# A change to a kernel

A Trainium2 kernel in raw Bass. Each change is traced through the code before it is run; then its result is given, and at the end why.

## The inputs

From the reference program:

~~~python
D_MODEL = 1024
BATCH = 1
SEQ = 256
DEPTH = 1
MIX_WIDTH = D_MODEL
N_MLSTM_HEADS = 4
MLSTM_HEAD_DIM = 128
MLSTM_WIDTH = N_MLSTM_HEADS * MLSTM_HEAD_DIM
N_SB_HEADS = 8
SB_HEAD_DIM = 64
SB_WIDTH = N_SB_HEADS * SB_HEAD_DIM
CONV_WIDTH = 4
MLSTM_CHUNK = 128
SB_BLOCK = 128
PROJ_WIDTH = 4 * MLSTM_WIDTH + 2 * N_MLSTM_HEADS + 3 * SB_WIDTH
PROJ_SPLITS = (2 * MLSTM_WIDTH, 3 * MLSTM_WIDTH, 4 * MLSTM_WIDTH,
               4 * MLSTM_WIDTH + N_MLSTM_HEADS, 4 * MLSTM_WIDTH + 2 * N_MLSTM_HEADS)
MEM_TOKENS = 256
N_XATTN_HEADS = 4
XATTN_HEAD_DIM = D_MODEL // N_XATTN_HEADS
PEER_HEADS = 8
PEER_N_KEYS = 128
PEER_N_EXPERTS = PEER_N_KEYS * PEER_N_KEYS
PEER_TOPK = 16
PEER_QUERY_DIM = 256
PEER_HALF = PEER_QUERY_DIM // 2
PEER_CHUNK = 128
EPS = 1e-6
DEPTH_2 = 2
N_META = 16
D_CONV = 512
CONV_A_WIDTH = 3
DN_HEADS = 4
DN_HEAD_DIM = 128
DN_DIM = DN_HEADS * DN_HEAD_DIM
DN_CONV_WIDTH = 4
DN_CHUNK = 64
D_MIX = D_CONV + DN_DIM
SWA_HEADS = 16
SWA_KV_HEADS = 4
def setup_inputs(seed=0):
    out = dict(first_inputs(seed))
    for name, value in second_inputs(seed + 1).items():
        if name != "x":
            out[name + "_2"] = value
    return out
def setup_inputs(seed=0):
    import zlib
    import numpy as np
    out = dict(_drawn_inputs(seed))
    spreads = {}
    factors = {'conv_b': 2.932,
     'igate_b': 64.0,
     'mlstm_norm_g': 3.519,
     'sb_norm_g': 3.438,
     'xattn_norm_g': 8.0,
     'mem_norm_g': 8.0,
     'ffn_norm_g': 7.608,
     'dn_norm_w_2': 3.315,
     'swa_q_norm_w_2': 8.0,
     'swa_k_norm_w_2': 8.0,
     'swa_sinks_2': 8.0}
    for name, (base, spread) in spreads.items():
        noise = np.random.default_rng([zlib.crc32(name.encode()), seed]).standard_normal(out[name].shape)
        drawn = base * np.exp(spread * noise) if base else spread * noise
        out[name] = __import__('jax').numpy.asarray(drawn.astype(out[name].dtype))
    for name, factor in factors.items():
        out[name] = (out[name] * factor).astype(out[name].dtype)
    return out
~~~

## The kernel

This version passes the check below. Parts that the changes do not touch are left out, as marked.

~~~python
from contextlib import ExitStack
import numpy as np
import concourse.bass as bass
from concourse import mybir
F32 = mybir.dt.float32
F32R = mybir.dt.float32r
U32 = mybir.dt.uint32
ALU = mybir.AluOpType
ACT = mybir.ActivationFunctionType
AX = mybir.AxisListType
P = 128
T1 = 256
T2 = 272
D = 1024
NC = 8
EPS = 1e-6
NEG = -1.0e30
LOWEST = -3.0e38
NSLOT = 4
SLOTW = 2048
CHUNKS = [(0, 16), (16, 128), (144, 128)]
LEVELS = [1, 2, 4, 8, 16, 32, 64]
VEC = [("mix_g", 8), ("xat_g", 8), ("mem_g", 8), ("ffn_g", 8), ("fin_g", 8), ("conv_w", 32), ("conv_b", 8),
       ("ml_g", 4), ("sb_g", 4), ("an0", 8), ("an1", 8), ("fn0", 8), ("fn1", 8), ("conv_a", 12), ("dn_conv", 48),
       ("dn_g", 1), ("sq_g", 1), ("sk_g", 1), ("sinks", 16), ("fc0", 66), ("fc1", 66),
# ... lines 26 to 32 stand in the diff
        out[name] = (at, n)
        at += n
    return out, at
VCOL, NVEC = columns(VEC)
CCOL, NCON = columns(CON)
# ... lines 38 to 44 stand in the diff
        self.name, self.sem, self.n, self.items, self.seen = name, sem, 0, [], {}
    def wait(self, toks):
        for t in toks:
            if t is None:
                continue
            if isinstance(t, list):
                self.wait(t)
                continue
            sem, v = t
            if self.seen.get(sem.name, 0) < v:
                self.seen[sem.name] = v
                self.items.append(("wait", sem, v))
    def op(self, fn, *toks):
        self.wait(toks)
        self.n += 1
        self.items.append(("op", fn, self.sem, 1))
        return (self.sem, self.n)
    def quiet(self, fn):
        self.items.append(("op", fn, None, 0))
    def dma(self, fn, sem, *toks):
        self.wait(toks)
        self.items.append(("op", fn, sem, 16))
    def run(self, eng):
        for it in self.items:
            if it[0] == "wait":
                eng.wait_ge(it[1], it[2])
            else:
                ins = it[1](eng)
                if it[2] is not None:
                    ins.then_inc(it[2], it[3])
class Ring:
    def __init__(self, bufs):
        self.bufs, self.marks, self.busy, self.i = bufs, [[] for _ in bufs], [False] * len(bufs), 0
    def get(self):
        free = [(self.i + n) % len(self.bufs) for n in range(len(self.bufs))]
        free = [k for k in free if not self.busy[k]]
        assert free, "all buffers are in use"
        k = free[0]
        self.i = k + 1
        self.busy[k] = True
        return k, self.bufs[k], self.marks[k]
    def idle(self):
        return not all(self.busy)
    def free(self, k, *toks):
        self.busy[k] = False
        self.marks[k] = list(toks)
def interleave(gens, depth):
    live, todo = [], list(gens)
    while live or todo:
        if todo and len(live) < depth:
            live.append(todo.pop(0))
        for g in list(live):
            try:
                next(g)
            except StopIteration:
                live.remove(g)
def together(main, side, every):
    n, live = 0, True
    for _ in main:
        n += 1
        if live and n % every == 0:
            live = next(side, None) is not None
    for _ in side:
        pass
def pipelined(gens, depth):
    live, todo = [], list(gens)
    while live or todo:
        if todo and len(live) < depth:
            live.append(todo.pop(0))
        for g in list(live):
            try:
                next(g)
            except StopIteration:
                live.remove(g)
        yield
def build(nc, d):
    top = ExitStack()
    with top:
        def sbuf(ctx, name, shape, dt=F32):
            return ctx.enter_context(nc.sbuf_tensor(name, shape, dt))
        def sem(name):
            return top.enter_context(nc.semaphore(name))
        V = Queue("vector", sem("s_v"))
        A = Queue("scalar", sem("s_a"))
        G = Queue("gpsimd", sem("s_g"))
        PE = Queue("tensor", sem("s_pe"))
        SP = Queue("sync", None)
        def barrier():
            marks = [(q.sem, q.n) for q in (V, A, G, PE) if q.n]
            for q in (V, A, G, PE):
                q.wait(marks)
        con = sbuf(top, "con", [P, NCON])
        vec = sbuf(top, "vec", [P, NVEC])
        gates1 = sbuf(top, "gates1", [P, 8, 8])
        gates2 = sbuf(top, "gates2", [P, 8, 8])
        xT = sbuf(top, "xT", [P, NC, T2])
        XR = xT[:, :, 16:T2]
        sqT = sbuf(top, "sqT", [P, NC, T2])
        rsb = sbuf(top, "rsb", [P, T2])
        slabs = sbuf(top, "slabs", [P, NSLOT, SLOTW])
        first = top.enter_context(ExitStack())
        hT = sbuf(first, "hT", [P, NC, T1])
        banks = [top.enter_context(nc.psum_tensor(f"bank{i}", [P, 512], F32)) for i in range(8)]
        PM = Ring(banks[0:2])
        PA = Ring(banks[2:8])
        def C(name, lo=0, hi=None):
            at, n = CCOL[name]
            return con[:, at + lo:at + (n if hi is None else hi)]
        def vcol(name, i, np_=P):
            at, _ = VCOL[name]
            return vec[0:np_, at + i:at + i + 1]
        ident = C("ident")
        s_in = sem("s_in")
        s_x = sem("s_x")
        s_meta = sem("s_meta")
# ... lines 160 to 165 left out
        INP = (s_in, 64)
        XIN = (s_x, 16)
        slab_sem = [sem(f"s_slab{i}") for i in range(NSLOT)]
        order = [(name, i) for name, n, _, _, _ in STREAM for i in range(n)]
        place = {key: n for n, key in enumerate(order)}
        shape = {name: (kc, f) for name, _, kc, f, _ in STREAM}
# ... lines 172 to 175 left out
        def load_slabs(upto):
            while issued[0] < min(upto, len(order)):
# ... lines 178 to 185 left out
                SP.dma(go, slab_sem[s], released.get(n - NSLOT))
# ... lines 187 to 226 left out
        def mm(out, pairs, *toks, first=True, last=True):
            PE.wait(toks)
            n = len(pairs)
            for k, pr in enumerate(pairs):
                o = pr[2] if len(pr) > 2 else out
                def go(e, o=o, l=pr[0], r=pr[1], a=(first and k == 0), b=(last and k == n - 1)):
                    return e.matmul(o, l, r, start=a, stop=b, skip_group_check=True)
                if k < n - 1:
                    PE.quiet(go)
            return PE.op(go)
        def tr(out, in_, np_, *toks):
            return PE.op(lambda e: e.transpose(out, in_, ident[0:np_, 0:np_]), *toks)
        def act(out, in_, func, *toks, bias=0.0, scale=1.0, accum=None):
            def go(e):
                if accum is not None:
                    return e.activation(out, in_, func, bias=bias, scale=scale, accum_out=accum)
                return e.activation(out, in_, func, bias=bias, scale=scale)
            return A.op(go, *toks)
        def copyA(out, in_, *toks):
            return act(out, in_, ACT.Copy, *toks)
        def copyV(out, in_, *toks):
            return V.op(lambda e: e.tensor_copy(out, in_), *toks)
        def tt(out, a, b, op, *toks, q=None):
            return (q or V).op(lambda e: e.tensor_tensor(out, a, b, op), *toks)
        def ts(out, a, s1, op0, *toks, s2=None, op1=None):
            if op1 is None:
                return V.op(lambda e: e.tensor_scalar(out, a, s1, None, op0), *toks)
            return V.op(lambda e: e.tensor_scalar(out, a, s1, s2, op0, op1), *toks)
        def stt(out, a, s, b, op0, op1, *toks):
            return V.op(lambda e: e.scalar_tensor_tensor(out=out, in0=a, scalar=s, in1=b, op0=op0, op1=op1), *toks)
        def scan(out, a, b, op0, op1, *toks):
            return V.op(lambda e: e.tensor_tensor_scan(out, a, b, 0.0, op0, op1), *toks)
        def recip(out, in_, *toks):
            return V.op(lambda e: e.reciprocal(out, in_), *toks)
        def rmax(out, in_, *toks):
            return V.op(lambda e: e.reduce_max(out, in_, AX.X), *toks)
        def rsum(out, in_, *toks):
            return V.op(lambda e: e.reduce_sum(out, in_, AX.X), *toks)
# ... lines 265 to 272 left out
        def rstd(out, ms, *toks):
            t = act(out, ms, ACT.Sqrt, *toks, bias=C("eps")[0:out.shape[0], :])
            return recip(out, out, t)
# ... lines 276 to 279 left out
        def norm(src, dst, g, T, ready, dst_free=(), eps_bank=PA):
            k, b, fr = eps_bank.get()
            PE.wait([fr])
# ... lines 283 to 294 left out
        def split(dst, c, src, *toks):
            hi, lo = dst
            t = copyA(hi[:, c, :], src, *toks)
            return tt(lo[:, c, :], src, hi[:, c, :].bitcast(F32), ALU.subtract, t)
        def proj(name, i, rhs, T, ready, evac, PM=PM, keep=False):
            w, ab, wt = terms(name, i)
            kc, f = shape[name]
            n = f // P
            for j in range(n):
                k, b, fr = PM.get()
                each_c = isinstance(ready, list) and len(ready) == kc
                PE.wait([wt, fr] if each_c else [wt, ready, fr])
                for c in range(kc):
                    m = mm(b[:, 0:T], [(w[p][:, c, j * P:(j + 1) * P], rhs[q][:, c, 0:T]) for p, q in ab],
                           ready[c] if each_c else None, first=(c == 0), last=(c == kc - 1))
                if j == n - 1:
                    terms_done(name, i, m)
                t = evac(j, b, m)
                if t is not None or not keep:
                    PM.free(k, t)
                yield k
        def proj_tok(name, i, lhs, blocks, ready, evac):
            w, ab, wt = terms(name, i)
            kc, f = shape[name]
            for n, (s, ln) in enumerate(blocks):
                k, b, fr = PM.get()
                m = mm(b[0:ln, 0:f], [(lhs[q][:, c, s:s + ln], w[p][:, c, 0:f]) for c in range(kc) for p, q in ab],
                       wt, ready, fr)
                if n == len(blocks) - 1:
                    terms_done(name, i, m)
                PM.free(k, evac(n, b, m))
                yield k
# ... lines 327 to 336 left out
        def all_steps(*gens):
            for g in gens:
                yield from g
        def drain(g):
            for _ in g:
                pass
# ... lines 343 to 365 left out
        with ExitStack() as ph:
# ... lines 367 to 378 left out
            hm = norm(XR, hT, "mix_g", T1, XIN)
# ... lines 380 to 382 left out
            def conv_evac(base):
                def go(j, b, m):
                    c = base + j
                    k, i, fr = preR.get()
                    t0 = copyA(pre[:, i, 3:3 + T1], b[:, 0:T1], m, fr)
# ... lines 388 to 397 left out
            for i in range(4):
                drain(proj("w_in", i, h1, T1, hm, conv_evac(2 * i)))
            v_ready = [None] * 4
# ... lines 401 to 406 left out
            for i in range(2):
                drain(proj_tok("w_in", 4 + i, h1, TB, hm, v_evac(i)))
# ... lines 409 to 414 left out
            for i in range(2):
                drain(proj("w_in", 6 + i, h1, T1, hm, o_evac(2 * i)))
            k, b, fr = PA.get()
            m1 = mm(b[0:4, 0:T1], [(gates1[:, c, 0:4], hT[:, c, 0:T1]) for c in range(NC)], hm, INP, fr)
            m2 = mm(b[0:4, T1:2 * T1], [(gates1[:, c, 4:8], hT[:, c, 0:T1]) for c in range(NC)])
            li, lf, Bc, cc, tmp, MR = (rows[:, i, :] for i in range(6))
            mrow = rows[:, 6:8, :]
            t1 = ts(li, b[0:4, 0:T1], vcol("ib", 0, 4), ALU.add, m1, m2, INP)
            t2 = ts(tmp, b[0:4, T1:2 * T1], vcol("fb", 0, 4), ALU.add, m2)
# ... lines 424 to 438 left out
            def mlstm(h):
                kb, bb, frb = PA.get()
# ... lines 441 to 443 left out
                PE.wait([qk_ready[h], qk_ready[4 + h], frS])
# ... lines 445 to 448 left out
                t0 = stt(ea[:, 0:T1], bb[:, 0:T1], ccol[:, 0, h:h + 1], C("nmi", 0, T1), ALU.add, ALU.add, mb, c_ready, fre)
                yield
                t1 = stt(ea[:, T1:384], bb[:, P:T1], ccol[:, 1, h:h + 1], C("nmi", T1, 384), ALU.add, ALU.add, mb)
                yield
                kx, ex, frx = t384.get()
# ... lines 454 to 462 left out
                PE.wait([tp, v_ready, frN])
# ... lines 464 to 478 left out
                tq = act(ea[:, 0:T1], ex[:, 0:T1], ACT.Square, t, mN)
# ... lines 480 to 507 left out
            s_mem = sem("s_mem")
# ... lines 509 to 522 left out
            def stick(h):
                p, lo = h // 2, 64 * (h % 2)
                hi = lo + 64
                kS, S, frS = PA.get()
                PE.wait([s_ready[("q", p)], s_ready[("k", p)], frS])
# ... lines 528 to 538 left out
                PE.wait([t, frC])
# ... lines 540 to 548 left out
                PE.wait([t, [s_ready[("v", i)] for i in range(4)], frO])
# ... lines 550 to 561 left out
                kz, sq, frz = t384.get()
# ... lines 563 to 578 left out
            for i in range(4):
                drain(proj("w_out", i, [mixed], T1, mix_ready, ev(2 * i)))
            barrier()
        with ExitStack() as ph:
            qT = sbuf(ph, "qT", [P, 8, T1])
            oT = sbuf(ph, "oT", [P, 8, T1])
            eb = Ring([sbuf(ph, f"eb{i}", [P, T1]) for i in range(8)])
            pT = Ring([sbuf(ph, f"pT{i}", [P, 2, T1]) for i in range(4)])
            st = sbuf(ph, "st", [P, 8, 4])
            hm = norm(XR, hT, "xat_g", T1, xm)
            q_ready = [None] * 8
# ... lines 590 to 594 left out
            for i in range(4):
                drain(proj("wq", i, h1, T1, hm, q_evac(2 * i)))
            o_ready = [None] * 8
            def xhead(h):
# ... lines 599 to 621 left out
                PE.wait([frT])
# ... lines 623 to 626 left out
                kp, pt, frp = pT.get()
# ... lines 628 to 642 left out
            for i in range(4):
                drain(proj("wo", i, [oT], T1, o_ready, ev(2 * i)))
            barrier()
        mid.close()
        with ExitStack() as ph:
# ... lines 648 to 658 left out
            s2 = sbuf(ph, "s2", [P, 2, 256])
# ... lines 660 to 667 left out
            s_sub = sem("s_sub")
            A.dma(lambda e: e.dma_start(sub[:, :, :], d["subT"][:, :, :]), s_sub)
            hm = norm(XR, hT, "ffn_g", T1, xm)
# ... lines 671 to 729 left out
            for h in range(8):
# ... lines 731 to 735 left out
                drain(proj("pq", h, h1, T1, hm, qp_evac))
                k, b, fr = PA.get()
                PE.wait([fr, (s_sub, 16)])
# ... lines 739 to 747 left out
                if h == 0:
                    token_major()
                    drain(choose(0, 0))
            NU, NV_ = 8, 7
            GRP = 8
# ... lines 753 to 756 left out
            s_u = [sem(f"s_u{i}") for i in range(NU)]
            s_w = [sem(f"s_w{i}") for i in range(NV_)]
# ... lines 759 to 772 left out
            for q in range(2 * P + LAG):
                if q < 2 * P:
# ... lines 775 to 784 left out
                    if e_ % GRP == GRP - 1:
                        gs = slice(g * GRP, (g + 1) * GRP)
# ... lines 787 to 790 left out
                if q >= LAG:
# ... lines 792 to 799 left out
                    PE.wait([t, (s_w[k], vcnt[k])])
# ... lines 801 to 821 left out
        HH = [sbuf(top, f"hh{q}", [P, NC, T2], F32R) for q in range(2)]
        WHL = Ring([sbuf(top, f"whl{i}", [P, 2, SLOTW], F32R) for i in range(3)])
        AB = [HH[0], HH[1]]
# ... lines 825 to 828 left out
        def norm2(g, ready, free=None):
            k, b, fr = PA.get()
            PE.wait([fr])
# ... lines 832 to 846 left out
        def ffn(l, hm, after):
            with ExitStack() as ph:
# ... lines 849 to 855 left out
                def up_evac(c):
                    def go(j, b, m):
                        if j == 0:
                            k, s, fr = R4.get()
                            t0 = copyA(gp[:, s, 2:2 + T2], b[:, 0:T2], m, fr)
# ... lines 861 to 865 left out
                def gated(c):
                    k, s, t, b, m, kb = held[c]
# ... lines 868 to 872 left out
                for c in range(22):
# ... lines 874 to 878 left out
                    kb = next(steps)
                    held[c] += (kb,)
                    drain(steps)
# ... lines 882 to 884 left out
                for c in range(8):
                    name = f"dn{l}"
                    k, b, fr = PA.get()
                    for half in range(2):
                        w, ab, wt = terms(name, 2 * c + half)
                        pairs = [(w[p][:, q, :], actT[r][:, 11 * half + q, :]) for q in range(11) for p, r in ab]
                        PE.wait([wt, a_ready[11 * half:11 * half + 11], fr])
# ... lines 892 to 894 left out
                hm = norm2(after, out) if after else None
                barrier()
                return out, hm
        hm = norm2("an0", xm)
        with ExitStack() as ph:
# ... lines 900 to 933 left out
            def conv2_evac(base):
                def go(j, b, m):
                    c = base + j
                    k, i, fr = preR.get()
                    t0 = copyA(pre[:, i, 3:3 + T2], b[:, 0:T2], m, fr)
# ... lines 939 to 966 left out
            k2, b2, fr2 = PA.get()
            m1 = mm(b[0:4, 0:T2], [(gates2[:, c, 0:4], sqT[:, c, :]) for c in range(NC)], hm, fr)
            m2 = mm(b2[0:4, 0:T2], [(gates2[:, c, 4:8], sqT[:, c, :]) for c in range(NC)], fr2)
            hm = hm + [m2]
# ... lines 971 to 993 left out
            def unit(base, scale, q, sq):
                t = [act(sq[:, h, :], qkv[:, base + h, :], ACT.Square, qkv_ready[base + h]) for h in range(4)]
                yield
                kb, b, frb = PA.get()
# ... lines 998 to 1002 left out
                for h in range(4):
                    kb, b, frb = PA.get()
# ... lines 1005 to 1009 left out
            def chunk(ci, marks, tk, tv, tb):
# ... lines 1011 to 1015 left out
                X, XT = X4[:, 0, :, :], X4[:, 1, :, :]
# ... lines 1017 to 1028 left out
                kb, b, frb = PA.get()
                PE.wait([tk, frb])
                m = each([(qkv[:, 4 + h, w], kbt[:, h, w], b[0:ln, h * ln:h * ln + ln]) for h in range(4)])
                yield
                kb2, b2, frb2 = PA.get()
                PE.wait([qkv_ready[0:8], frb2])
                m2 = each([(qkv[:, 4 + h, w], qkv[:, h, w], b2[0:ln, h * ln:h * ln + ln]) for h in range(4)])
# ... lines 1036 to 1043 left out
                tg = {0: tt(Q4[:, 0, :, :], A4[:, :, :], wide(lv[0:ln, 0, 0:ln]), ALU.mult, ta_)}
# ... lines 1045 to 1048 left out
                kb, b, frb = PA.get()
                PE.wait([frb, t])
# ... lines 1051 to 1056 left out
                for l in nl[1:]:
                    kb, b, frb = PA.get()
                    PE.wait([frb, t, tg[l]])
# ... lines 1060 to 1069 left out
                    kb, b, frb = PA.get()
                    PE.wait([frb, ty])
                    m = each([(Y4[:, h, :], XT[:, h, :], b[0:ln, h * ln:h * ln + ln]) for h in range(4)])
                    if more:
                        kb2, b2, frb2 = PA.get()
                        PE.wait([frb2])
                        m2 = each([(XT[:, h, :], Y4[:, h, :], b2[0:ln, h * ln:h * ln + ln]) for h in range(4)])
                        m = m2
                        yield
                        t2 = tt(X, X, heads(b2), ALU.subtract, m2)
# ... lines 1080 to 1085 left out
                kb, b, frb = PA.get()
                PE.wait([frb, tv])
# ... lines 1088 to 1090 left out
                if ci < 2:
                    kb2, b2, frb2 = PA.get()
                    PE.wait([frb2])
# ... lines 1094 to 1103 left out
            def delta():
                yield from pipelined([unit(0, float(128 ** -0.5), 0, bbt), unit(4, 1.0, 1, kbe)], 2)
                tb, tx = [None] * 4, [None] * 4
                for h in range(4):
                    kb, b, frb = PA.get()
                    m = mm(b[:, 0:T2], [(C("sel", h * P, h * P + P)[0:4, :], bd)], td, frb)
                    yield
                    tb[h] = copyA(bbt[:, h, :], b[:, 0:T2], m)
                    tx[h] = act(ebT[:, h, :], b[:, 0:T2], ACT.Exp, tb[h])
                    PA.free(kb, tx[h])
                while qkv_ready[11] is None:
                    yield
                tk, tv = [None] * 4, [None] * 4
                for h in range(4):
                    kb, b, frb = PA.get()
                    m = mm(b[:, 0:T2], [(C("sel", h * P, h * P + P)[0:4, :], be)], tbeta, frb)
                    yield
                    tk[h] = tt(kbt[:, h, :], qkv[:, 4 + h, :], b[:, 0:T2], ALU.mult, m, qkv_ready[4 + h])
                    v_ = qkv[:, 8 + h, :]
                    tv[h] = tt(v_, v_, b[:, 0:T2], ALU.mult, qkv_ready[8 + h])
                    PA.free(kb, tv[h])
                tke = tt(kbe[:, :, :], kbt[:, :, :], ebT[:, :, :], ALU.mult, tk, tx, q=G)
                marks = {}
                yield from pipelined([chunk(ci, marks, tk, tv, tb) for ci in (1, 2, 0)], 3)
                qe = qkv[:, 0:4, :]
                tqe = tt(qe, qe, ebT[:, :, :], ALU.mult, [mk[3] for mk in marks.values()], q=G)
                tS, last_o, last_v = None, None, marks[2]
                for ci, (s, ln) in enumerate(CHUNKS):
                    w = slice(s, s + ln)
                    mk = marks[ci]
                    R = Vb[ci]
                    t = mk
                    if ci:
                        kb, b, frb = PA.get()
                        PE.wait([tS, tke, frb])
                        m = each([(kbe[:, h, w], St[:, h, :], b[0:ln, h * P:h * P + P]) for h in range(4)])
                        yield
                        t = tt(R, Vb[ci][:, :, :], b[0:ln, :].rearrange("p (h i) -> p h i", h=4), ALU.subtract, m, mk)
                        PA.free(kb, t)
                    kb, b, frb = PA.get()
                    PE.wait([t, mk, frb])
                    m = each([(XX[ci][:, 1, h, :], R[:, h, :], b[0:ln, h * P:h * P + P]) for h in range(4)])
                    yield
                    tv_ = copyA(Vn[0:ln, :, :], b[0:ln, :].rearrange("p (h i) -> p h i", h=4), m, last_v)
                    PA.free(kb, tv_)
                    yield
                    if ci < 2:
                        kc, bc, frc = PA.get()
                        PE.wait([tv_, frc, mk])
                        mS = each([(Kd[ci][:, h, :], Vn[0:ln, h, :], bc[:, h * P:h * P + P]) for h in range(4)])
                    kb, b, frb = PA.get()
                    PE.wait([tv_, tqe, frb, mk])
                    for h in range(4):
# ... lines 1157 to 1159 left out
                        m = mm(b[:, h * ln:h * ln + ln], pr)
                    last_v = m
                    yield
                    if ci == 0:
                        tS = copyV(St[:, :, :], bc[:, :].rearrange("p (h i) -> p h i", h=4), mS, marks[2])
                    elif ci == 1:
                        tS = [stt(St[:, h, :], St[:, h, :], ebT[:, h, s + ln - 1:s + ln], bc[:, h * P:h * P + P],
                                  ALU.mult, ALU.add, mS, m) for h in range(4)]
                    if ci < 2:
                        PA.free(kc, tS)
                    last_o = copyA(kbt[:, :, w], b[:, 0:4 * ln].rearrange("p (h i) -> p h i", h=4), m, tke)
                    PA.free(kb, last_o)
                    yield
                t = act(kbe[:, :, :], kbt[:, :, :], ACT.Square, last_o)
                yield
                kb, b, frb = PA.get()
                m = mm(b[0:4, 0:T2], [(C("selc", 4 * h, 4 * h + 4), kbe[:, h, :]) for h in range(4)], t, frb)
                yield
                r4 = nrm[:, 0, :]
                t = act(r4, b[0:4, 0:T2], ACT.Sqrt, m, bias=C("eps")[0:4, :], scale=1.0 / 128)
                yield
                t = recip(r4, r4, t)
                PA.free(kb, t)
                yield
                for h in range(4):
                    kb, b, frb = PA.get()
                    m = mm(b[:, 0:T2], [(C("sel", h * P, h * P + P)[0:4, :], r4)], t, frb)
                    yield
                    o_ = kbt[:, h, :]
                    u = stt(o_, o_, vcol("dn_g", 0), b[:, 0:T2], ALU.mult, ALU.mult, m)
                    PA.free(kb, u)
                    mix_ready[4 + h] = tt(mixed[:, 4 + h, :], o_, mixed[:, 4 + h, :], ALU.mult, u, z_ready[h])
            for i in range(4):
                drain(proj("w_in2", i, AB, T2, hm, conv2_evac(2 * i)))
            together(delta(),
                     all_steps(*[proj("w_in2", 4 + i, AB, T2, hm, conv2_evac(8 + 2 * i)) for i in range(2)],
                               *[proj("w_in2", 6 + i, AB, T2, hm, z_evac(2 * i)) for i in range(2)],
                               *[proj("w_in2", 8 + i, AB, T2, hm, gate_evac(2 * i)) for i in range(6)]), 3)
            done = (PE.sem, PE.n)
            mr = [split(AB, c, mixed[:, c, :], mix_ready[c], done) for c in range(NC)]
            xm = [None] * 8
            ev = add_x(T2, xm)
            for i in range(4):
                drain(proj("w_out2", i, AB, T2, mr, ev(2 * i)))
            hm = norm2("fn0", xm, mr)
            barrier()
        xm, hm = ffn(0, hm, "an1")
        with ExitStack() as ph:
            qT = sbuf(ph, "qT2", [P, 8, T2])
            kT = sbuf(ph, "kT2", [P, 4, T2])
# ... lines 1210 to 1307 stand in the diff
                drain(proj("so", i, AB, T2, mr, ev(2 * i)))
            hm = norm2("fn1", xm, mr)
            barrier()
        xm, _ = ffn(1, hm, None)
        s_out = sem("s_out")
        for c in range(NC):
            SP.dma(lambda e, c=c: e.dma_start(d["outT"][c * P:c * P + P, :], xT[:, c, 16:T2]), s_out, xm[c])
        SP.wait([(s_out, 16 * NC)])
        block = top.enter_context(nc.Block())
        @block.sync
        def _(e):
            SP.run(e)
        @block.vector
        def _(e):
            V.run(e)
        @block.scalar
        def _(e):
            A.run(e)
        @block.gpsimd
        def _(e):
            G.run(e)
        @block.tensor
        def _(e):
            PE.run(e)
def constants():
    c = np.zeros((P, NCON), np.float32)
    def put(name, a):
        at, n = CCOL[name]
        c[0:a.shape[0], at:at + n] = a
    i = np.arange(P)
    put("ident", np.eye(P))
    put("o1024", np.full((P, P), 1.0 / 1024))
    put("o128", np.full((P, P), 1.0 / 128))
    put("bd64", (i[:, None] // 64 == i[None, :] // 64) / 64.0)
    put("ltri", (i[:, None] >= i[None, :]) * 1.0)
    put("ones", np.ones((P, P)))
    z = np.zeros((P, P))
    inc = np.where(i[:, None] <= i[None, :], 0.0, NEG)
    stc = np.where(i[:, None] < i[None, :], 0.0, NEG)
    put("nmi", np.concatenate([inc, z, inc], 1))
    put("nms", np.concatenate([stc, z, stc], 1))
    put("iota", np.broadcast_to(np.arange(16.0), (P, 16)))
    sel = np.zeros((4, 4, P))
    for h in range(4):
        sel[h, h, :] = 1.0
    put("sel", sel.reshape(4, 512))
    lv = [((i[None, :] // (2 * q) == i[:, None] // (2 * q)) & (i[None, :] // q % 2 == 1) & (i[:, None] // q % 2 == 0)) * 1.0
          for q in LEVELS]
    put("lvl", np.concatenate(lv, 1))
    m16 = np.zeros((P, 16))
    cur = np.where(i[None, :] <= i[:, None], 0.0, NEG)
    prev = np.where(i[None, :] > i[:, None], 0.0, NEG)
    put("mb1", np.concatenate([m16, prev, cur], 1))
    put("mb0", np.concatenate([m16, cur], 1))
    put("mbm", cur[0:16, 0:16])
# ... lines 1363 to 1368 stand in the diff
def cols_of(a):
    a = a.reshape(a.shape[0] // P, P, -1)
    return a.transpose(1, 0, 2).reshape(P, -1)
def kernel(**inputs):
    import concourse.bacc as _bacc
    from concourse.bass_utils import run_bass_kernel_spmd as _run
# ... lines 1375 to 1380 stand in the diff
        vec[0:x.shape[0], at:at + n] = x
    for name, src in (("mix_g", "mix_norm_g"), ("xat_g", "xattn_norm_g"), ("mem_g", "mem_norm_g"), ("ffn_g", "ffn_norm_g"),
                      ("conv_b", "conv_b"), ("ml_g", "mlstm_norm_g"), ("sb_g", "sb_norm_g"), ("dn_g", "dn_norm_w_2")):
        put(name, cols_of(a[src][0]))
    put("fin_g", cols_of(a["final_norm_g"]))
    put("conv_w", cols_of(a["conv_w"][0].T))
    for l in range(2):
        put(f"an{l}", cols_of(a["attn_norm_w_2"][l]))
        put(f"fn{l}", cols_of(a["ffn_norm_w_2"][l]))
        put(f"fc{l}", cols_of(a["ffn_conv_w_2"][l].T))
    put("conv_a", cols_of(a["conv_a_w_2"][0].T))
    put("dn_conv", cols_of(a["dn_conv_w_2"][0].T))
    put("sq_g", cols_of(np.concatenate([a["swa_q_norm_w_2"][0]] * 2)))
    put("sk_g", cols_of(np.concatenate([a["swa_k_norm_w_2"][0]] * 2)))
    put("sinks", np.broadcast_to(a["swa_sinks_2"][0], (P, 16)))
    put("ib", a["igate_b"][0][:, None])
    put("fb", a["fgate_b"][0][:, None])
    put("alog", a["dn_a_log_2"][0][:, None])
    put("dtb", a["dn_dt_bias_2"][0][:, None])
    arr["vec"] = vec
    w = a["w_in"][0]
    arr["gates1"] = np.ascontiguousarray(w[:, 2048:2056].reshape(8, P, 8).transpose(1, 0, 2))
    w2 = a["mix_w_in_2"][0]
    arr["gates2"] = np.ascontiguousarray(w2[:, 3584:3592].reshape(8, P, 8).transpose(1, 0, 2))
    arr["xT"] = np.ascontiguousarray(a["x"][0].T)
    arr["memT"] = np.ascontiguousarray(a["mem"][0].T)
    arr["metaT"] = np.ascontiguousarray(a["meta_tokens_2"].T)
    arr["subT"] = np.ascontiguousarray(a["peer_subkeys"][0].reshape(16, P, P).transpose(2, 0, 1))
    arr["u"] = np.ascontiguousarray(a["peer_u"][0])
    arr["v"] = np.ascontiguousarray(a["peer_v"][0])
    def twice(x):
        return np.repeat(x.reshape(D, 4, 1, 64), 2, axis=2).reshape(D, 512)
    def paired(x):
        return x.reshape(D, 2, 22, P).transpose(0, 2, 1, 3).reshape(D, 5632)
    def by_chunk(x):
        return x[:, [0, 2, 1], :].reshape(D, 3, 4, P).transpose(0, 2, 1, 3).reshape(D, 1536)
    def by_halves(x):
        return x.reshape(2, 11 * P, 8, P).transpose(1, 2, 0, 3).reshape(11 * P, 2048)
    src = {"w_in": np.concatenate([w[:, :2048], w[:, 2056:]], 1), "wkv": a["xattn_wkv"][0], "w_out": a["w_out"][0],
           "wq": a["xattn_wq"][0], "wo": a["xattn_wo"][0], "pq": a["peer_wq"][0],
           "w_in2": np.concatenate([w2[:, 1536:3584], by_chunk(w2[:, 0:1536].reshape(D, 3, 512))], 1),
           "w_out2": a["mix_w_out_2"][0], "up0": paired(a["ffn_w_up_2"][0]), "dn0": by_halves(a["ffn_w_down_2"][0]),
           "sq": a["swa_wq_2"][0], "sk": twice(a["swa_wk_2"][0]), "sv": twice(a["swa_wv_2"][0]), "so": a["swa_wo_2"][0],
           "up1": paired(a["ffn_w_up_2"][1]), "dn1": by_halves(a["ffn_w_down_2"][1])}
    for name, n, kc, f, _ in STREAM:
        arr[name] = pack(src[name], n, kc, f)
    nc = _bacc.Bacc("TRN2", target_bir_lowering=False, num_devices=1)
    arrays, d = {}, {}
    for name, x in arr.items():
        arrays[f"in_{name}"] = x
        d[name] = nc.dram_tensor(f"in_{name}", x.shape, mybir.dt.from_np(x.dtype), kind="ExternalInput").ap()
# ... lines 1432 to 1434 left out
    return np.ascontiguousarray(r.results[0]["out_T"].T).reshape(1, T1, D)
~~~

## The check

Each version is built for the chip and then run in the instruction-level simulator with its race detector on. The run must end, and the outputs must be finite and agree with the reference within bounds. A version can fail by a data race, a semaphore race, a deadlock, NaN or inf, wrong values, a read of memory that it has not written, or a refusal by the build. The simulator fills memory that was never written with NaN and refuses most reads of bytes that still belong to an earlier tile.

## Change 1, to the kernel above

~~~diff
--- before.py
+++ after.py
@@ -26,7 +26,7 @@
        ("ib", 1), ("fb", 1), ("alog", 1), ("dtb", 1)]
 CON = [("ident", 128), ("o1024", 128), ("o128", 128), ("bd64", 128), ("ltri", 128), ("ones", 128),
        ("nmi", 384), ("nms", 384), ("iota", 16), ("sel", 512), ("lvl", 7 * 128), ("mb1", 272), ("mb0", 144),
-       ("mbm", 16), ("one272", 272), ("eps", 1), ("selc", 16)]
+       ("mbm", 16), ("one272", 272), ("eps", 1), ("selc", 16), ("selq", 128)]
 def columns(layout):
     at, out = 0, {}
     for name, n in layout:
@@ -38,7 +38,7 @@
 STREAM = [("w_in", 14, 8, 256, False), ("wkv", 8, 8, 256, False), ("w_out", 4, 8, 256, False),
           ("wq", 4, 8, 256, False), ("wo", 4, 8, 256, False), ("pq", 8, 8, 256, False),
           ("w_in2", 14, 8, 256, True), ("w_out2", 4, 8, 256, True), ("up0", 22, 8, 256, True), ("dn0", 16, 11, 128, True),
-          ("sv", 2, 8, 256, True), ("sk", 2, 8, 256, True), ("sq", 4, 8, 256, True), ("so", 4, 8, 256, True),
+          ("sk", 2, 8, 256, True), ("sq", 4, 8, 256, True), ("sv", 2, 8, 256, True), ("so", 4, 8, 256, True),
           ("up1", 22, 8, 256, True), ("dn1", 16, 11, 128, True)]
 class Queue:
     def __init__(self, name, sem):
@@ -1210,98 +1210,194 @@
             vt = sbuf(ph, "vt2", [P, 3, 512])
             oT = sqT
             gq = sbuf(ph, "gq", [P, 1])
-            tq = Ring([sbuf(ph, f"tw{i}", [P, T2]) for i in range(2)])
-            pb_ = Ring([sbuf(ph, f"pb{i}", [P, T2]) for i in range(7)])
-            pt_ = Ring([sbuf(ph, f"pt{i}", [P, 3, P]) for i in range(7)])
-            st = sbuf(ph, "st2", [P, 16, 3, 6])
+            tq = Ring([sbuf(ph, f"tw{i}", [P, T2]) for i in range(3)])
+            pb_ = Ring([sbuf(ph, f"pb{i}", [P, 2, T2]) for i in range(5)])
+            pt_ = Ring([sbuf(ph, f"pt{i}", [P, 6, P]) for i in range(5)])
+            st = sbuf(ph, "st2", [P, 8, 2, 7, 2])
+            p0 = sbuf(ph, "p0", [16, 16, 16])
+            pt0 = sbuf(ph, "ptm", [16, 16, 16])
+            st0 = sbuf(ph, "st0", [16, 6, 16])
+            nq = sbuf(ph, "nq", [16, T2])
+            nk_ = sbuf(ph, "nk", [4, T2])
+            selb = sbuf(ph, "selb", [16, 8 * P])
+            s_selb = sem("s_selb")
+            A.dma(lambda e: e.dma_start(selb[:, :], d["selb"][:, :]), s_selb)
             tg = ts(gq[:, :], vcol("sq_g", 0), 0.125, ALU.mult)
             q_ready, k_ready, v_ready = [None] * 8, [None] * 4, [None] * 6
-            def qk_evac(buf, base, gcol, mark):
+            def raw_evac(buf, base, row, n, sel, mark):
                 def go(j, b, m):
                     c = base + j
                     k, sq, fr = tq.get()
-                    t0 = copyV(buf[:, c, :], b[:, 0:T2], m)
+                    t0 = mark[c] = copyV(buf[:, c, :], b[:, 0:T2], m)
                     t = act(sq[:, :], b[:, 0:T2], ACT.Square, m, t0, fr)
-                    kb, b2, frb = PA.get()
-                    m2 = mm(b2[:, 0:T2], [(C("bd64"), sq[:, :])], t, frb)
-                    t2 = rstd(sq[:, :], b2[:, 0:T2], m2)
-                    PA.free(kb, t2)
-                    mark[c] = stt(buf[:, c, :], buf[:, c, :], gcol, sq[:, :], ALU.mult, ALU.mult, t2, t0, tg)
-                    tq.free(k, mark[c])
-                    return [t0, t]
+                    m2 = mm(row, [(sel(c), sq[:, :])], t, first=(c == 0), last=(c == n - 1))
+                    tq.free(k, m2)
+                    row_done[n] = m2
+                    return t
                 return go
+            row_done = {}
+            def scaled(buf, n, rows_, bank, back, gcol, mark, scale):
+                t = act(rows_, bank[1][0:rows_.shape[0], 0:T2], ACT.Sqrt, row_done[n],
+                        bias=C("eps")[0:rows_.shape[0], :], scale=scale)
+                PA.free(bank[0], t)
+                yield
+                t = recip(rows_, rows_, t)
+                yield
+                for c in range(n):
+                    kb, b, frb = PA.get()
+                    m = mm(b[:, 0:T2], [(back(c), rows_)], t, frb, (s_selb, 16))
+                    yield
+                    mark[c] = stt(buf[:, c, :], buf[:, c, :], gcol, b[:, 0:T2], ALU.mult, ALU.mult, m, mark[c], tg)
+                    PA.free(kb, mark[c])
             def v_evac2(half):
                 def go(n, b, m):
                     ln = CHUNKS[n][1]
                     v_ready[3 * half + n] = copyA(vt[0:ln, n, half * 256:half * 256 + 256], b[0:ln, 0:256], m)
                     return v_ready[3 * half + n]
                 return go
+            kbank, qbank = PA.get(), PA.get()
+            PE.wait([kbank[2], qbank[2]])
             for i in range(2):
-                drain(proj_tok("sv", i, AB, CHUNKS, hm, v_evac2(i)))
-            for i in range(2):
-                drain(proj("sk", i, AB, T2, hm, qk_evac(kT, 2 * i, vcol("sk_g", 0), k_ready)))
+                drain(proj("sk", i, AB, T2, hm,
+                           raw_evac(kT, 2 * i, kbank[1][0:4, 0:T2], 4, lambda c: C("selc", 4 * c, 4 * c + 4), k_ready)))
+            together(all_steps(*[proj("sq", i, AB, T2, hm,
+                                      raw_evac(qT, 2 * i, qbank[1][0:16, 0:T2], 8,
+                                               lambda c: C("selq", 16 * c, 16 * c + 16), q_ready)) for i in range(4)]),
+                     scaled(kT, 4, nk_[:, :], kbank, lambda c: C("sel", c * P, c * P + P)[0:4, :], vcol("sk_g", 0), k_ready,
+                            1.0 / 128), 1)
+            together(scaled(qT, 8, nq[:, :], qbank, lambda c: selb[:, c * P:c * P + P], gq[:, 0:1], q_ready, 1.0 / 64),
+                     all_steps(*[proj_tok("sv", i, AB, CHUNKS, hm, v_evac2(i)) for i in range(2)]), 1)
+            PB = Ring(banks)
+            PB.marks = PM.marks + PA.marks
             o_ready = {}
-            KEYS = [(16, [0], "mbm"), (144, [0, 1], "mb0"), (272, [0, 1, 2], "mb1")]
-            def attend(h, n):
-                c, lo, g = h // 2, 64 * (h % 2), h // 4
-                hi = lo + 64
-                s0, ln = CHUNKS[n]
+            sinks = vec[:, VCOL["sinks"][0]:VCOL["sinks"][0] + 16]
+            def meta():
+                sb = [PB.get(), PB.get()]
+                PE.wait([sb[0][2], sb[1][2], q_ready, k_ready])
+                ms = [None] * 2
+                for h in range(16):
+                    lo, c = 64 * (h % 2), h // 2
+                    ms[h % 2] = mm(sb[h % 2][1][0:16, 16 * c:16 * c + 16], [(qT[lo:lo + 64, h // 2, 0:16], kT[lo:lo + 64, h // 4, 0:16])])
+                yield
+                s = [st0[:, i, :] for i in range(6)]
+                def along(x):
+                    return x.unsqueeze(2).to_broadcast([16, 16, 16])
+                p4 = p0[:, :, :].rearrange("p (c i) j -> p c i j", i=2)
+                t = []
+                for i, (kb, b, _) in enumerate(sb):
+                    t.append(tt(p4[:, :, i, :], b[0:16, 0:128].rearrange("p (c j) -> p c j", c=8),
+                                C("mbm")[0:16, :].unsqueeze(1).to_broadcast([16, 8, 16]), ALU.add, ms[i]))
+                    PB.free(kb, t[i])
+                yield
+                t = rmax(s[0], p0[:, :, :], t)
+                t = tt(s[1], s[0], sinks[0:16, :], ALU.max, t)
+                yield
+                u = tt(s[2], sinks[0:16, :], s[1], ALU.subtract, t)
+                t = tt(p0[:, :, :], p0[:, :, :], along(s[1]), ALU.subtract, t)
+                yield
+                u = act(s[2], s[2], ACT.Exp, u)
+                t = act(p0[:, :, :], p0[:, :, :], ACT.Exp, t)
+                yield
+                t = rsum(s[3], p0[:, :, :], t)
+                t = tt(s[4], s[3], s[2], ALU.add, t, u)
+                yield
+                t = recip(s[5], s[4], t)
+                yield
+                t = tt(p0[:, :, :], p0[:, :, :], along(s[5]), ALU.mult, t)
+                yield
+                kb, b, frb = PB.get()
+                PE.wait([frb, t])
+                for h in range(16):
+                    m = tr(b[0:16, 16 * h:16 * h + 16], p0[:, h, :], 16)
+                yield
+                t = copyA(pt0[:, :, :], b[0:16, 0:256].rearrange("p (h j) -> p h j", h=16), m)
+                PB.free(kb, t)
+                yield
+                kb, b, frb = PB.get()
+                PE.wait([frb, t, v_ready])
+                for h in range(16):
+                    g = h // 4
+                    m = mm(b[:, 16 * h:16 * h + 16], [(vt[0:16, 0, g * P:g * P + P], pt0[:, h, :])])
+                yield
+                v4 = b[:, 0:256].rearrange("p (c i t) -> p c i t", c=8, i=2)
+                for i in range(2):
+                    lo = 64 * i
+                    t = copyA(oT[lo:lo + 64, :, 0:16], v4[lo:lo + 64, :, i, :], m)
+                PB.free(kb, t)
+                for c in range(8):
+                    o_ready[(c, 0)] = t
+            KEYS = {1: (144, [1], "mb0"), 2: (272, [1, 2], "mb1")}
+            def pair(c, n):
+                g = c // 2
+                s0 = CHUNKS[n][0]
                 nk, parts, mask = KEYS[n]
-                s = st[0:ln, h, n, :]
-                snk = vcol("sinks", h, ln)
-                while q_ready[c] is None:
-                    yield
-                kb, b, frb = PA.get()
-                m = mm(b[0:ln, 0:nk], [(qT[lo:hi, c, s0:s0 + ln], kT[lo:hi, g, 0:nk])], q_ready[c], k_ready[g], frb)
-                yield
+                s = [st[:, c, n - 1, i, :] for i in range(7)]
+                snk = sinks[:, 2 * c:2 * c + 2]
                 kp, p, frp = pb_.get()
-                t = tt(p[0:ln, 0:nk], b[0:ln, 0:nk], C(mask)[0:ln, :], ALU.add, m, frp)
-                PA.free(kb, t)
-                yield
-                t = rmax(s[:, 0:1], p[0:ln, 0:nk], t)
-                yield
-                t = ts(s[:, 1:2], s[:, 0:1], snk, ALU.max, t, s2=-1.0, op1=ALU.mult)
-                yield
-                t1 = act(s[:, 2:3], snk, ACT.Exp, t, bias=s[:, 1:2])
-                yield
-                t2 = act(p[0:ln, 0:nk], p[0:ln, 0:nk], ACT.Exp, t, bias=s[:, 1:2], accum=s[:, 3:4])
-                yield
-                t = tt(s[:, 4:5], s[:, 2:3], s[:, 3:4], ALU.add, t1, t2)
-                yield
-                t = recip(s[:, 5:6], s[:, 4:5], t)
-                yield
-                t = ts(p[0:ln, 0:nk], p[0:ln, 0:nk], s[:, 5:6], ALU.mult, t)
-                yield
-                kt, bt, frt = PA.get()
-                for q in parts:
-                    a, kl = CHUNKS[q]
-                    m = tr(bt[0:kl, q * P:q * P + ln], p[0:ln, a:a + kl], ln, t, frt)
-                pb_.free(kp, m)
+                sb = []
+                for i in range(2):
+                    lo = 64 * i
+                    kb, b, frb = PB.get()
+                    m = mm(b[:, 0:nk], [(qT[lo:lo + 64, c, s0:s0 + P], kT[lo:lo + 64, g, 0:nk])], q_ready[c], k_ready[g], frb)
+                    sb.append((kb, b, m))
+                yield
+                t = []
+                for i, (kb, b, m) in enumerate(sb):
+                    t.append(tt(p[:, i, 0:nk], b[:, 0:nk], C(mask), ALU.add, m, frp))
+                    PB.free(kb, t[i])
+                yield
+                t = rmax(s[0], p[:, :, 0:nk], t)
+                yield
+                t = tt(s[1], s[0], snk, ALU.max, t)
+                u = tt(s[2], snk, s[1], ALU.subtract, t)
+                t = ts(s[1], s[1], -1.0, ALU.mult, t)
+                yield
+                t = [act(p[:, i, 0:nk], p[:, i, 0:nk], ACT.Exp, t, bias=s[1][:, i:i + 1], accum=s[4][:, i:i + 1])
+                     for i in range(2)]
+                t.append(act(s[3], s[2], ACT.Exp, u))
+                yield
+                t = tt(s[5], s[3], s[4], ALU.add, t)
+                t = recip(s[6], s[5], t)
+                yield
+                t = tt(p[:, :, 0:nk], p[:, :, 0:nk], s[6].unsqueeze(2).to_broadcast([P, 2, nk]), ALU.mult, t)
+                yield
+                km, bm, frm = PB.get()
+                kt, bt, frt = PB.get()
+                PE.wait([t, frm, frt])
+                np_ = len(parts)
+                for i in range(2):
+                    for q in parts:
+                        a = CHUNKS[q][0]
+                        at = (np_ * i + q - 1) * P
+                        m = tr(bt[:, at:at + P], p[:, i, a:a + P], P)
+                for i in range(2):
+                    m2 = tr(bm[0:16, i * P:i * P + P], p[:, i, 0:16], P)
+                pb_.free(kp, m2)
+                yield
                 kx, pt, frx = pt_.get()
-                t = copyA(pt[0:16, 0, 0:ln], bt[0:16, 0:ln], m, frx)
-                yield
-                tt_ = t
-                if len(parts) > 1:
-                    src = bt[:, P:P * len(parts)].rearrange("p (q i) -> p q i", i=P)
-                    tt_ = copyA(pt[:, 1:len(parts), :], src, m, frx)
-                PA.free(kt, t, tt_)
-                yield
-                ko, bo, fro = PA.get()
-                m = mm(bo[:, 0:ln], [(vt[0:CHUNKS[q][1], q, g * P:g * P + P], pt[0:CHUNKS[q][1], q, 0:ln]) for q in parts],
-                       t, tt_, v_ready, fro)
+                t = copyA(pt[:, 0:2 * np_, :].rearrange("p a i -> p (a i)"), bt[:, 0:2 * np_ * P], m, frx)
+                PB.free(kt, t)
+                t2 = copyV(pt[0:16, 4:6, :].rearrange("p a i -> p (a i)"), bm[0:16, 0:2 * P], m2, frx)
+                PB.free(km, t2)
+                yield
+                ko, bo, fro = PB.get()
+                PE.wait([t, t2, v_ready, fro])
+                gs = slice(g * P, g * P + P)
+                for i in range(2):
+                    m = mm(bo[:, i * P:i * P + P],
+                           [(vt[:, q, gs], pt[:, np_ * i + q - 1, :]) for q in parts] + [(vt[0:16, 0, gs], pt[0:16, 4 + i, :])])
                 pt_.free(kx, m)
                 yield
-                t = copyV(oT[lo:hi, c, s0:s0 + ln], bo[lo:hi, 0:ln], m)
-                PA.free(ko, t)
-                yield
-                o_ready[(h, n)] = t
-            qside = all_steps(*[proj("sq", i, AB, T2, hm, qk_evac(qT, 2 * i, gq[:, 0:1], q_ready)) for i in range(4)])
-            next(qside)
-            next(qside)
-            together(pipelined([attend(h, n) for h in range(16) for n in range(3)], 5), qside, 8)
+                cp = copyA if n == 2 else copyV
+                for i in range(2):
+                    lo = 64 * i
+                    t = cp(oT[lo:lo + 64, c, s0:s0 + P], bo[lo:lo + 64, i * P:i * P + P], m)
+                PB.free(ko, t)
+                o_ready[(c, n)] = t
+            drain(pipelined([meta()] + [pair(c, n) for c in range(8) for n in (1, 2)], 3))
+            PM.marks, PA.marks = PB.marks[0:2], PB.marks[2:8]
             done = (PE.sem, PE.n)
-            mr = [split(AB, c, oT[:, c, :], [o_ready[(2 * c + i, n)] for i in range(2) for n in range(3)], done)
-                  for c in range(NC)]
+            mr = [split(AB, c, oT[:, c, :], [o_ready[(c, n)] for n in range(3)], done) for c in range(NC)]
             xm = [None] * 8
             ev = add_x(T2, xm)
             for i in range(4):
@@ -1363,6 +1459,10 @@
     put("one272", np.ones((P, 272)))
     put("eps", np.full((P, 1), EPS))
     put("selc", np.broadcast_to(np.eye(4).reshape(1, 16), (P, 16)))
+    sq = np.zeros((P, 8, 16))
+    for q in range(8):
+        sq[0:64, q, 2 * q] = sq[64:P, q, 2 * q + 1] = 1.0
+    put("selq", sq.reshape(P, 128))
     return c
 def pack(w, n, kc, f):
     return np.ascontiguousarray(w.reshape(kc, P, n, f).transpose(2, 1, 0, 3).reshape(n, P, kc * f))
@@ -1375,6 +1475,10 @@
     a = {k: np.asarray(v) for k, v in inputs.items()}
     arr = {}
     arr["con"] = constants()
+    sb = np.zeros((16, 8, 2, 64), np.float32)
+    for h in range(16):
+        sb[h, h // 2, h % 2, :] = 1.0
+    arr["selb"] = sb.reshape(16, 1024)
     vec = np.zeros((P, NVEC), np.float32)
     def put(name, x):
         at, n = VCOL[name]
~~~

### Trace

1. Hunks in order.
 - `CON` gains `selq` (128 columns).
 - `STREAM` reorders slabs to sk, sq, sv.
 - The attention phase gets new rings `tq` (3), `pb_` (5 of [P,2,272]) and `pt_` (5 of [P,6,128]), plus `st`, `p0`, `pt0`, `st0`, `nq`, `nk_`, `selb` and semaphore `s_selb`.
 - `qk_evac` becomes `raw_evac` plus `scaled`, with row sums in the held banks `kbank` and `qbank`.
 - A ring `PB` covers all eight banks; `attend` becomes `meta` plus `pair`.
 - The host side fills `selq` and `selb`.

2. Space. `con` is 3809 floats, 15236 B. With `vec` 1340, gates 512, `xT` and `sqT` 17408, `rsb` 1088, `slabs` 32768, `HH` 17408 and `WHL` 49152, the top level is 134912 B. The phase holds `qT` 8704, `kT` 4352, `vt` 6144, `tq` 3264, `pb_` 10880, `pt_` 15360, `st` 896, `p0` and `pt0` 2048, `st0` 384, `nq` and `nk_` 2176, `selb` 4096: about 58.3 KB. The sum is near 193 KB, below the 208 KiB the Trainium skill's SBUF page calls usable. Buffers in left-out lines cannot be added, but about 19 KB remains.

3. Slab order. Is consumption in stream order? `sk` 0,1 is drained first, then `sq` 0..3 as main of `together`, then `sv` 0,1 as side of the second `together`. That matches the new `STREAM`. `pack` and `src` are keyed by name, so the host data follows. The body of `load_slabs` is partly left out, but its order is the one printed.

4. `raw_evac`, first trip: sk, i=0, j=0, c=0. `copyV` to `kT[:,0,:]` waits m; Square reads the same bank after t0, so ACT and DVE never share it. Then `m2 = mm(row, [(sel(c), sq)], t, first=True, last=False)` writes `kbank[0:4,0:272]`. Trips c=1,2 pass first=False; c=3 ends the group. Could another start clear these bits? The bank is busy in `PA`, so `get` cannot return it. For q, c=0..7 accumulate in `qbank` alone. The first write waits `kbank[2], qbank[2]`.
 `tq.free(k, m2)` orders reuse of `sq` behind PE, and the returned t, which waited t0, releases the `PM` bank.

5. Values of the row sums. `selc` columns 4c..4c+4 hold unit row c, so row c sums 128 partitions. `twice` repeats each k head, and 1/128 therefore gives the mean over 64. `selq[0:64,q,2q]` and `[64:,q,2q+1]` put the halves in rows 2c and 2c+1, scaled by 1/64. Going back, `sel[h,h,:]` broadcasts row c to 128 partitions; `selb[h, h//2, h%2, :]` gives each half its row. Both agree.

6. `scaled` inside `together`. It yields None, so `live = next(side, None) is not None` turns False after one step. Are the remaining steps lost? `for _ in side: pass` runs them. So Sqrt of the k rows is issued after the first sq step and the rest follow the sq projections. `row_done[4]` exists by then, and `row_done[8]` exists before the second `together`. In that one the side yields integers and continues. `k_ready` and `q_ready` are final before attention is traced.

7. `selb`. The DMA on the scalar queue follows `ffn`'s barrier; PE waits `(s_selb, 16)`, the full count, before the first multiply. `arr["selb"]` feeds `d["selb"]`. Every byte of [16,1024] is loaded.

8. `PB`. Is any bank still held when it is made? `scaled` freed both row banks and all projections are drained; `PB.marks = PM.marks + PA.marks` follows the order banks[0:2], banks[2:8]. Afterwards the marks go back by the same split. Depth 3 with at most two banks per generator uses six of eight, so the assertion cannot fire.

9. `meta`. Heads alternate K rows 0:64 and 64:128. The Trainium skill's PSUM page warns that different row tiles must not write one bank at once; `sb[h % 2]` gives each its own bank. ms[0] comes from h=14 and ms[1] from h=15, each last in its bank. Column 16c within 128, then `p4[:, :, i, :]`, puts head 2c+i at index h. Softmax with max over sinks, exp, sum plus sink term and reciprocal passes a token at every step. Transposes fill 256 columns; products fill 256 columns of `[128,16]`; the copies take rows lo of both parities into `oT[..., 0:16]`. The second token covers the first copy, since the same in-order engine increments the count.

10. `pair`, first trip c=0, n=1. nk=144, mask `mb0`, parts [1]. Two score banks serve the two row tiles. p is masked after frp, and `rmax` yields [P,2]. Then `u = tt(s[2], snk, s[1], ...)` and `t = ts(s[1], s[1], -1.0, ...)` run back to back. Does the second overwrite `s[1]` before u has read it? No wait names u. Both are on VectorE, a strict FIFO queue, and the skill's Vector page says the next op starts after the pipe empties, adding that one not held may start earlier; its stale cases are read-after-write. Here the earlier op reads and the later writes elements only after its own pass through the pipe, so on a chip the read likely leads. This looks safe, though no semaphore closes it.

11. Continuing: Exp of both halves waits the negated maximum, with accumulators in separate columns of s[4]. s[5], s[6] and the broadcast multiply carry tokens. `at=(np_*i+q-1)*P` gives 0,128 for n=1 and 0..384 for n=2, so one bank. `bm[0:16, 0:256]` takes the meta keys. `copyA` fills `pt[:,0:2*np_]`, `copyV` fills `pt[0:16,4:6]`; the reads use exactly those. The unused slots 2..3 for n=1 are not read.

12. Output product. Each i accumulates parts of K=128, then K=16 with `vt[0:16,0,gs]`. The second group's start clears bits in the bank, but group i=0 is already complete, and the clear keeps data. Last trip c=7, n=2: g=3, gs 384:512, s0=144, nk=272, `mb1` 272 wide; all in range. `oT` rows lo receive bo rows lo, valid because v is doubled.

13. Ring reuse and the end. The sixth `pb_` user waits PE's m2 and the sixth `pt_` user waits the last product. `o_ready` has n=0,1,2 for every c, and `split` waits these and `done`. All tokens name operations already traced, so no wait cycle arises. `unsqueeze` and `to_broadcast` stride-zero reads are ordinary access patterns on one partition range.

14. Weighing: no certain fault was found. The riskiest new access is the overwrite of `s[1]` by `ts` behind u, with only the in-order Vector queue and no wait between them; the next is the held row banks, closed by `kbank, qbank = PA.get(), PA.get()` with the wait on their marks. If a failure appears, a race on `s[1]` is the likeliest. The forecast is a pass.

Verdict before the run: it passes the check (chance of passing: 79 in 100).

### Result

The version passed the check.

## Why change 1 passed

A near version failed with a data race:

~~~text
PsumBankConflict: PSUM bank conflict (core 0): PE WRITE(bank0) and the earlier PE WRITE(bank0) both use PSUM bank 0, partitions 0-31, and nothing orders them: the earlier instruction is PE instruction #4698 and engine PE is only synchronized with PE instructions through #4697. PSUM collision: two Tensor Engine matmuls from different row tiles (stationary operands at SBUF partitions 0 and 64, tiling mode 64x32) write the same PSUM bank quadrant (partitions 0-15 and 0-15) without ordering. The PE array runs different row tiles of one tiling mode concurrently; on trn2 this is NRT error 1004 (PSUM_COLLISION) at 4 or more fp32 columns per matmul and silently wrong sums at 1-2 columns.
[cut]
~~~

From that version to this one:

~~~diff
--- before.py
+++ after.py
@@ -1273,16 +1273,20 @@
             sinks = vec[:, VCOL["sinks"][0]:VCOL["sinks"][0] + 16]
             def meta():
-                kb, b, frb = PB.get()
-                PE.wait([frb, q_ready, k_ready])
+                sb = [PB.get(), PB.get()]
+                PE.wait([sb[0][2], sb[1][2], q_ready, k_ready])
+                ms = [None] * 2
                 for h in range(16):
-                    lo = 64 * (h % 2)
-                    m = mm(b[0:16, 16 * h:16 * h + 16], [(qT[lo:lo + 64, h // 2, 0:16], kT[lo:lo + 64, h // 4, 0:16])])
+                    lo, c = 64 * (h % 2), h // 2
+                    ms[h % 2] = mm(sb[h % 2][1][0:16, 16 * c:16 * c + 16], [(qT[lo:lo + 64, h // 2, 0:16], kT[lo:lo + 64, h // 4, 0:16])])
                 yield
                 s = [st0[:, i, :] for i in range(6)]
                 def along(x):
                     return x.unsqueeze(2).to_broadcast([16, 16, 16])
-                t = tt(p0[:, :, :], b[0:16, 0:256].rearrange("p (h j) -> p h j", h=16),
-                       C("mbm")[0:16, :].unsqueeze(1).to_broadcast([16, 16, 16]), ALU.add, m)
-                PB.free(kb, t)
+                p4 = p0[:, :, :].rearrange("p (c i) j -> p c i j", i=2)
+                t = []
+                for i, (kb, b, _) in enumerate(sb):
+                    t.append(tt(p4[:, :, i, :], b[0:16, 0:128].rearrange("p (c j) -> p c j", c=8),
+                                C("mbm")[0:16, :].unsqueeze(1).to_broadcast([16, 8, 16]), ALU.add, ms[i]))
+                    PB.free(kb, t[i])
                 yield
                 t = rmax(s[0], p0[:, :, :], t)
~~~

The easiest place to break is the score product in `meta`. Its sixteen matmuls alternate stationary rows: `lo` is 0 for even heads and 64 for odd ones.

The near version sent them all to one bank through `b[0:16, 16 * h:16 * h + 16]`, with no wait between them. Its message reports two PE writes to bank 0, from stationary operands at partitions 0 and 64 in tiling mode 64x32, and "nothing orders them". The heads are not named; a neighbouring even and odd head is likely. Disjoint columns did not help, because the collision is per bank and quadrant. The rule comes from the message and the PSUM skill page: different row tiles may not write one bank at the same time. The message puts 4 or more columns at error 1004, and each matmul here writes 16.

The passing line `sb[h % 2][1][0:16, 16 * c:16 * c + 16]` gives each row tile its own bank, so one bank holds eight heads of one tile. Each bank's reader waits on `ms[i]`, its last matmul (h=14 and h=15), and `p4[:, :, i, :]` puts the heads back in order. `pair` keeps the same separation by calling `PB.get()` once per `i`.

The trace in hindsight. Step 9 decided it: it asks which row tile each head uses, cites the shared-bank warning and closes it with `sb[h % 2]`. The near version's message confirms that this was a real hazard. Step 14 ranked other accesses higher, the `s[1]` overwrite first and the held row banks second, and left out the `meta` banks. The pass shows that the checker accepted the unwaited `s[1]` overwrite of step 10; its order on a chip is not run, and the simulator pass does not settle it. Step 2 rested partly on left-out buffers and step 3 partly on left-out lines of `load_slabs`; the build and run fit both.

To carry over. When several small matmuls are packed into one PSUM bank without waits, check the start partition of each stationary operand: those from different row tiles of one tiling mode that write the same quadrant need separate banks, or a wait or an explicit drain between them, even where their columns are disjoint.
